# A change to a kernel

A Trainium2 kernel in Tile. Each change is traced through the code before it is run; then its result is given, and at the end why.

## The inputs

From the reference program:

~~~python
D_MODEL = 1024
BATCH = 1
SEQ = 1024
DEPTH = 1
GRID_W = 64
CTX_LEN = 256
D_SSD = D_MODEL
SSD_HEADDIM = 64
SSD_HEADS = D_SSD // SSD_HEADDIM
SSD_GROUPS = 4
SSD_HEADS_PER_GROUP = SSD_HEADS // SSD_GROUPS
SSD_STATE = 128
CONV_W = 5
CHUNK = 128
CONV_DIM = D_SSD + 2 * SSD_GROUPS * SSD_STATE
D_FOURIER = D_MODEL // 2
FOURIER_GROUPS = 4
FOURIER_CH = D_FOURIER // FOURIER_GROUPS
D_MIX = D_SSD + D_FOURIER
D_PROJ = D_SSD + CONV_DIM + 2 * SSD_HEADS + D_FOURIER
N_EXPERT_GROUPS = 4
EXPERTS_PER_GROUP = 8
N_EXPERTS = N_EXPERT_GROUPS * EXPERTS_PER_GROUP
TOP_K_INNER = 2
D_EXPERT = D_MODEL // 2
EXPERT_BLOCK = 128
EPS = 1e-6
kernel_name = 'hybrid_ssd_fourier_hmoe_dit_block'
_drawn_inputs = setup_inputs
def setup_inputs(seed: int = 0) -> dict:
    key = jax.random.key(seed)
    ks = jax.random.split(key, 26)
    f32 = jnp.float32
    def nrm(k, shape, scale):
        return jax.random.normal(k, shape, f32) * scale
    def gain(k, shape):
        return 1.0 + 0.05 * jax.random.normal(k, shape, f32)
    dt0 = jnp.exp(jax.random.uniform(ks[10], (DEPTH, 2, SSD_HEADS), f32,
                                     math.log(1e-3), math.log(1e-1)))
    dt_bias = dt0 + jnp.log(-jnp.expm1(-dt0))
    a_log = jnp.log(jax.random.uniform(ks[11], (DEPTH, 2, SSD_HEADS), f32, 1.0, 16.0))
    return {
        'x': nrm(ks[0], (BATCH, SEQ, D_MODEL), 1.0),
        'c': nrm(ks[1], (BATCH, D_MODEL), 1.0),
        'ctx': nrm(ks[2], (BATCH, CTX_LEN, D_MODEL), 1.0),
        'c_ctx': nrm(ks[3], (D_MODEL,), 1.0),
        'w_mod': nrm(ks[4], (DEPTH, D_MODEL, 6 * D_MODEL), D_MODEL ** -0.5),
        'b_mod': nrm(ks[5], (DEPTH, 6 * D_MODEL), 0.02),
        'norm1': gain(ks[6], (DEPTH, D_MODEL)),
        'w_in': nrm(ks[7], (DEPTH, D_MODEL, D_PROJ), D_MODEL ** -0.5),
        'conv_w': nrm(ks[8], (DEPTH, CONV_W, CONV_DIM), CONV_W ** -0.5),
        'conv_b': nrm(ks[9], (DEPTH, CONV_DIM), 0.02),
        'dt_bias': dt_bias,
        'a_log': a_log,
        'd_skip': gain(ks[12], (DEPTH, SSD_HEADS)),
        'ssd_norm': gain(ks[13], (DEPTH, D_SSD)),
        'w_four': nrm(ks[14], (DEPTH, FOURIER_GROUPS, FOURIER_CH, FOURIER_CH), FOURIER_CH ** -0.5),
        'w_out': nrm(ks[15], (DEPTH, D_MIX, D_MODEL), D_MIX ** -0.5),
        'norm2': gain(ks[16], (DEPTH, D_MODEL)),
        'w_rg': nrm(ks[17], (DEPTH, D_MODEL, N_EXPERT_GROUPS), D_MODEL ** -0.5),
        'b_rg': nrm(ks[18], (DEPTH, N_EXPERT_GROUPS), 0.01),
        'w_re': nrm(ks[19], (DEPTH, N_EXPERT_GROUPS, D_MODEL, EXPERTS_PER_GROUP), D_MODEL ** -0.5),
        'b_re': nrm(ks[20], (DEPTH, N_EXPERT_GROUPS, EXPERTS_PER_GROUP), 0.01),
        'w_eg': nrm(ks[21], (DEPTH, N_EXPERTS, D_MODEL, D_EXPERT), D_MODEL ** -0.5),
        'w_eu': nrm(ks[22], (DEPTH, N_EXPERTS, D_MODEL, D_EXPERT), D_MODEL ** -0.5),
        'w_ed': nrm(ks[23], (DEPTH, N_EXPERTS, D_EXPERT, D_MODEL), D_EXPERT ** -0.5),
        'final_norm': gain(ks[24], (D_MODEL,)),
    }
def setup_inputs(seed=0):
    import zlib
    import numpy as np
    out = dict(_drawn_inputs(seed))
    spreads = {}
    factors = {'d_skip': 5.047, 'b_rg': 3.161, 'b_re': 3.959}
    for name, (base, spread) in spreads.items():
        noise = np.random.default_rng([zlib.crc32(name.encode()), seed]).standard_normal(out[name].shape)
        drawn = base * np.exp(spread * noise) if base else spread * noise
        out[name] = jnp.asarray(drawn.astype(out[name].dtype))
    for name, factor in factors.items():
        out[name] = (out[name] * factor).astype(out[name].dtype)
    return out
~~~

## The kernel

This version passes the check below. Parts that the changes do not touch are left out, as marked.

~~~python
import itertools
from contextlib import ExitStack
import concourse.bass as bass
import concourse.tile as tile
from concourse import mybir
from concourse._compat import with_exitstack
F32 = mybir.dt.float32
F32R = mybir.dt.float32r
I32 = mybir.dt.int32
AF = mybir.ActivationFunctionType
ALU = mybir.AluOpType
AX = mybir.AxisListType
PSUM = bass.MemoryType.PSUM
DRAM = bass.MemoryType.DRAM
P = 128
D = 1024
KT = D // P
L = 1024
LC = 256
NQ = (L + LC) // P
NLAT = L // P
EPS = 1e-6
COL_XS, COL_B, COL_C, COL_DT, COL_F = 1024, 2048, 2560, 3072, 3104
# ... lines 24 to 31 stand in the diff
NRAW = 12
NPRE = (10, 12)
AHEAD = 2
NSPL = 4
# ... lines 36 to 38 left out
def block_kernel(ctx: ExitStack, tc: tile.TileContext, A):
    nc = tc.nc
    V, S, G, T = nc.vector, nc.scalar, nc.gpsimd, nc.tensor
    const = ctx.enter_context(tc.tile_pool(name="const", bufs=1))
    ps = ctx.enter_context(tc.tile_pool(name="ps", bufs=8, space=PSUM))
    dram = ctx.enter_context(tc.tile_pool(name="dram", bufs=1, space=DRAM))
# ... lines 45 to 47 left out
    def row_ap(ap, n, parts=P):
        return bass.AP(tensor=ap.tensor, offset=ap.offset, ap=[[0, parts], [1, n]])
    phase1 = ctx.enter_context(ExitStack())
    wctx = ctx.enter_context(ExitStack())
    stream = wctx.enter_context(tc.tile_pool(name="stream", bufs=2, side="right"))
    begin = ctx.enter_context(ExitStack())
    rows = begin.enter_context(tc.tile_pool(name="rows", bufs=1, side="right"))
    ident0 = rows.tile([P, P], F32, name="ident0")
    nc.scalar.dma_start(ident0, A["k_ident"])
# ... lines 57 to 61 left out
    rows_c = rows.tile([16, P], F32, name="rows_c")
    for i, nm in enumerate(("c", "c_ctx")):
        nc.scalar.dma_start(rows_c[8 * i:8 * i + 8, :],
                            bass.AP(tensor=A[nm].tensor, offset=A[nm].offset, ap=[[P, 8], [1, P]]))
    rows_a = rows.tile([P, P], F32, name="rows_a")
    r = 0
    for nm, n in (("norm1", 8), ("ssd_norm", 8), ("conv_b", 16), ("conv_w", 80), ("b_mod", 16)):
        src = A[nm]
# ... lines 70 to 72 left out
    cols = const.tile([P, 144], F32, name="cols")
# ... lines 74 to 92 left out
    neg_half = const.tile([P, 10], F32, name="neg_half")
    V.memset(neg_half, -0.5)
    ones = const.tile([P, P], F32, name="ones")
    V.memset(ones, 1.0)
    def rsqrt_mean(out, ssq, n, eps, pool):
        t = pool.tile([P, out.shape[1]], F32, name="rs_t", bufs=2)
        V.tensor_scalar(t, ssq, 1.0 / n, eps, op0=ALU.mult, op1=ALU.add)
        G.tensor_tensor(out, t, neg_half[:, : out.shape[1]], op=ALU.pow)
    nc.gpsimd.dma_start(sel4, A["k_sel4"])
    nc.gpsimd.dma_start(tri, A["k_tri"])
    dsk = const.tile([P, 8], F32, name="dsk")
    for j in range(2):
        nc.gpsimd.dma_start(dsk[64 * j:64 * j + 64, :],
                            bass.AP(tensor=A["d_skip"].tensor, offset=A["d_skip"].offset + j, ap=[[0, 64], [2, 8]]))
    x_in = A["x"][0]
    ctx_in = A["ctx"][0]
    w_mod = A["w_mod"][0]
    w_in = A["w_in"][0]
    main = phase1.enter_context(tc.tile_pool(name="main", bufs=1))
    amod = main.tile([P, 2, 8], F32, name="amod")
    bmod = main.tile([P, 2, 8], F32, name="bmod")
    h_hi = main.tile([P, KT, L], F32R, name="h_hi")
    h_lo = main.tile([P, KT, L], F32R, name="h_lo")
    four_d = dram.tile([4, P, L], F32, name="four_d")
    mod_d = dram.tile([4, D], F32, name="mod_d")
    H0_d = dram.tile([P, 4, 2, 256], F32, name="H0_d")
    order = [(c, P) for g in range(4) for c in (COL_XS + g * 256, COL_XS + g * 256 + P, COL_B + g * P)]
    order.append((COL_DT, 32))
# ... lines 121 to 123 left out
    for g in range(4):
        order += [(g * 256 + m * P, P) for m in range(2)]
        if g < 3:
            order += [(c, P) for c in group_cols(g + 1)]
    order += [(COL_F + g * P, P) for g in range(4)]
    ready = []
    nload = [0]
    def load_w():
        if nload[0] == len(order):
            return
        col, n = order[nload[0]]
        nload[0] += 1
        raw = stream.tile([P, KT, P], F32, name="w_raw")
        nc.sync.dma_start(raw[:, :, :n], w_in[:, col:col + n].rearrange("(k p) n -> p k n", p=P))
        hi = stream.tile([P, KT, P], F32R, name="w_hi")
        lo = stream.tile([P, KT, P], F32R, name="w_lo")
        S.activation(hi[:, :, :n], raw[:, :, :n], AF.Copy)
        G.tensor_tensor(lo[:, :, :n], raw[:, :, :n], hi[:, :, :n].bitcast(F32), op=ALU.subtract)
        ready.append((col, hi, lo))
    def next_w(col):
        if not ready:
            load_w()
        c, hi, lo = ready.pop(0)
        assert c == col
# ... lines 148 to 159 left out
    def hb(ap):
        return ap[:, :, None].to_broadcast([P, ap.shape[1], 64])
# ... lines 162 to 188 left out
    MW = 256
    def mod_rows(wp, slices, bufs=2, lag=1):
        def finish(s, acc, bm, n2):
            r, cs = s * MW // D, s * MW % D
            pt = bank((1, MW))
            T.matmul(pt, ones[:, 0:1], acc, start=True, stop=True)
            mr = wp.tile([1, MW], F32, name="mr")
            V.tensor_add(mr, pt, bm)
            if r == 2:
                V.scalar_tensor_tensor(mr, mr, 1.0, n2, op0=ALU.add, op1=ALU.mult)
            stores.append((mod_d[r:r + 1, cs:cs + MW], mr))
        prev, stores = [], []
        for s in slices:
            r, cs = s * MW // D, s * MW % D
# ... lines 203 to 270 left out
        S.activation(dhi, pt, AF.Identity, bias=bmod[:, j, k:k + 1], scale=amod[:, j, k:k + 1])
# ... lines 272 to 279 left out
    def mod_cols(n):
# ... lines 281 to 289 left out
        for i in range(KT):
            c0 = 16 * n + 2 * i
# ... lines 292 to 339 left out
    def latent_h():
        for hf in range(2):
# ... lines 342 to 345 left out
            for k in range(KT):
                if hf == 0 and k == 4:
                    norm_in(6, NQ)
                ts = slice(hf * 512, (hf + 1) * 512)
# ... lines 350 to 378 left out
    def dt_path(dp):
# ... lines 380 to 390 left out
        W = NQ * 32
# ... lines 392 to 400 left out
        S.activation(ex, ex, AF.Exp, scale=-1.0)
# ... lines 402 to 414 left out
        V.scalar_tensor_tensor(acc, acc, 2.0, sr, op0=ALU.add, op1=ALU.mult)
# ... lines 416 to 421 left out
        cs, tot = bank((P, W)), bank((P, W))
# ... lines 423 to 453 left out
    def context_states(cw):
        prev = None
        def finish(g, pss):
            h0 = cw.tile([P, 2, 256], F32, name="h0c")
            for d in range(2):
                V.tensor_mul(hv(h0[:, d, :]), hv(pss[0][:, d * 256:(d + 1) * 256]),
                             hb(dec[:, d, 1 if d == 0 else 0, 4 * g:4 * g + 4]))
                V.tensor_add(h0[:, d, :], h0[:, d, :], pss[1][:, d * 256:(d + 1) * 256])
            nc.sync.dma_start(H0_d[:, g], h0)
# ... lines 463 to 479 left out
    def proj_group(g, st):
# ... lines 481 to 483 left out
        for col, key in zip(group_cols(g), ("x0", "x1", "B", "C")):
# ... lines 485 to 487 left out
            dst = st["xs"][int(key[1])] if key[0] == "x" else st[key]
# ... lines 489 to 587 left out
    def ssd_group(g, st):
# ... lines 589 to 592 left out
        tok = gb.tile([P, NLAT, 384], F32, name="tok")
# ... lines 594 to 665 left out
        def gate(j, m):
# ... lines 667 to 669 left out
            ts = slice(j * 512, (j + 1) * 512)
# ... lines 671 to 676 left out
        last = NLAT - 1
# ... lines 678 to 721 left out
    begin.close()
    cwx.close()
    ga_ctx = ctx.enter_context(ExitStack())
    ga = ga_ctx.enter_context(tc.tile_pool(name="ga", bufs=1, side="right"))
    dtc = ctx.enter_context(ExitStack())
    dp = dtc.enter_context(tc.tile_pool(name="dtp", bufs=1))
    sp = dtc.enter_context(tc.tile_pool(name="csp", bufs=2))
    mdq = dtc.enter_context(tc.tile_pool(name="mdq", bufs=1))
    weave((chain(dt_path(dp), context_rest(), context_states(sp)), 38.0), (proj_group(0, sts[0]), 4 * TILE_W),
          (mod_rows(mdq, range(4, 12), 6, 2), 18.0))
    dtc.close()
    cstage.close()
    gb = ssd_ctx.enter_context(tc.tile_pool(name="gb", bufs=1))
    wk = ssd_ctx.enter_context(tc.tile_pool(name="wk", bufs=2))
    for g in range(4):
        nxt, w = [proj_z(g, sts[g])], 2
        if g < 3:
            nxt.append(proj_group(g + 1, sts[g + 1]))
# ... lines 740 to 744 left out
    ssd_ctx.close()
    phase1.close()
    late = ctx.enter_context(tc.tile_pool(name="late", bufs=1))
    g2row = late.tile([P, D], F32, name="g2row")
    NTAB = NE + NFIX + NX
# ... lines 750 to 755 stand in the diff
    iot = late.tile([P, NE], F32, name="iot")
# ... lines 757 to 763 stand in the diff
    gates = late.tile([P, NLAT, 2], F32, name="gates")
    base = late.tile([P, NLAT + 1, NE], F32, name="base")
    moe_ctx = ctx.enter_context(ExitStack())
    raw_pool = moe_ctx.enter_context(tc.tile_pool(name="raw", bufs=1))
    places_free = list(range(NRAW))
    def new_raw(shape, dt=F32):
        n = places_free.pop(0)
        return n, raw_pool.tile(shape, dt, name="e_raw", tag=f"e_raw{n}")
    phase2 = ctx.enter_context(ExitStack())
# ... lines 773 to 780 stand in the diff
    def load_wo(j, pool, tag, bufs, eng):
        n, k2 = j // 6, j % 6 * 2
        wo_raw[j] = pool.tile([P, 2, 512], F32, name="wo_raw", tag=tag, bufs=bufs)
        eng.dma_start(wo_raw[j], A["w_out"][0, k2 * P:(k2 + 2) * P, n * 512:(n + 1) * 512]
                      .rearrange("(k p) n -> p k n", p=P))
    def split_wo(j):
        w, raw = wo[j], wo_raw[j]
        if j % 6 < 4:
            for i in range(2):
                sn = sn_cols[:, j % 6 * 2 + i:j % 6 * 2 + i + 1]
                S.activation(w[:, 0, i], raw[:, i], AF.Copy, scale=sn)
                V.scalar_tensor_tensor(w[:, 1, i], raw[:, i], sn, w[:, 0, i].bitcast(F32), op0=ALU.mult,
                                       op1=ALU.subtract)
        else:
            S.activation(w[:, 0], raw, AF.Copy)
            V.tensor_tensor(w[:, 1], raw, w[:, 0].bitcast(F32), op=ALU.subtract)
    def tokens(g):
        edge, pab = specs.pop(g)
        ft = fo.tile([P, L], F32, name="ft", bufs=2)
# ... lines 800 to 832 left out
        G.tensor_tensor(mlo, mx, mhi.bitcast(F32), op=ALU.subtract)
# ... lines 834 to 836 left out
    def prep_rs(c):
        pr = bank((P, 1))
        T.matmul(pr, reds.pop(c), ones[:, 0:1], start=True, stop=True)
        rss[c] = opl.tile([P, 1], F32, name="rs")
        rsqrt_mean(rss[c], pr, D, 4 * EPS, opl)
# ... lines 842 to 868 left out
                load_ga(3 + i)
            yield 0.1
    weave((four_back(), 24.0), (prep_first(), 1.3))
# ... lines 872 to 877 stand in the diff
    nc.sync.dma_start(wr[:, :, 0:4], A["w_rg"][0].rearrange("(k p) g -> p k g", p=P))
    for g in range(4):
        nc.sync.dma_start(wr[:, :, 4 + 8 * g:12 + 8 * g], A["w_re"][0, g].rearrange("(k p) e -> p k e", p=P))
    br = op.tile([P, 36], F32, name="br")
    nc.sync.dma_start(br[:, 0:4], row_ap(A["b_rg"], 4))
    nc.sync.dma_start(br[:, 4:36], row_ap(A["b_re"], 32))
    mrows = op.tile([16, P], F32, name="mrows")
    nc.sync.dma_start(mrows, mod_d[1:3, :].rearrange("r (k p) -> (r k) p", p=P))
    def prep_four(c):
        split_mix(four_d, c, 4, ow)
        x1s[c] = ow.tile([P, D], F32, name="x1", bufs=3)
        return nc.sync.dma_start(x1s[c], x_in[c * P:(c + 1) * P, :])
    last_load = prep_four(0)
    for i in range(3, 6):
        load_wo(WO_ORDER[6 + i], ow, ("x1T", "x1T", "x1")[i - 3], (2, 2, 3)[i - 3], nc.sync)
# ... lines 893 to 896 left out
    for j, nm in ((0, "g1row"), (2, "a2row"), (1, "s2row")):
        row[j] = op.tile([P, D], F32, name=nm)
        with tc.issue_after(last_load.ins):
            nc.sync.dma_start(row[j], mod_d[j:j + 1, :].to_broadcast([P, D]))
# ... lines 901 to 903 left out
    def router_weights():
# ... lines 905 to 907 left out
        V.tensor_tensor(wra, wr, mcol[:, 8:16, None].to_broadcast([P, KT, 36]), op=ALU.mult)
        pt = bank((P, 36))
        for k in range(KT):
            T.matmul(pt, mcol[:, k:k + 1].to_broadcast([P, P]), wr[:, k, :], start=(k == 0), stop=(k == KT - 1))
        V.tensor_add(br, br, pt)
# ... lines 913 to 922 stand in the diff
    MT = 0.65
    def product(units):
        for c, n, part in units:
            if (c, 8) in mh:
                parts[c] = mh.pop((c, 8)) + mh.pop((c, 4))
                sq2s[c] = ow.tile([P, 2], F32, name="sq2", bufs=3)
            ks = range(8, 12) if part else range(0, 8)
            pt = acc[n, part] = bank()
            if (c, n, part) == (NLAT - 1, 1, 1):
                t = ow.tile([P, 512], F32, name="mixt")
                V.tensor_scalar_mul(t, acc[n, 0], rss[c])
                mix_in(c, slice(n * 512, (n + 1) * 512), t)
# ... lines 935 to 940 left out
            if part:
                cs = slice(n * 512, (n + 1) * 512)
                t = ow.tile([P, 512], F32, name="mixt")
                if (c, n, part) == (NLAT - 1, 1, 1):
                    for i in range(2):
                        ci = slice(n * 512 + i * 256, n * 512 + (i + 1) * 256)
# ... lines 947 to 949 left out
                else:
                    S.activation(t, acc[n, 0], AF.Copy, scale=rss[c])
                    V.tensor_add(t, t, pt)
                    mix_in(c, cs, t)
                S.activation(t, x1s[c][:, cs], AF.Square, accum_out=sq2s[c][:, n:n + 1])
    def second_norm(c):
        ts = slice(c * P, (c + 1) * P)
        x1, sq2 = x1s[c], sq2s[c]
# ... lines 958 to 960 left out
    def second_mod(c):
        ts = slice(c * P, (c + 1) * P)
        x1, sq2 = x1s[c], sq2s[c]
# ... lines 964 to 970 left out
    def turn(c, halves=(0, 1)):
        if 0 in halves:
            x1Ts[c] = ow.tile([P, KT, P], F32, name="x1T")
# ... lines 974 to 980 left out
    def router(c, halves=(0, 1)):
# ... lines 982 to 989 left out
        if c % 2 == 0:
            lgs[c // 2] = ow.tile([P, 2, 36], F32, name="lg")
        lg = lgs[c // 2]
        V.scalar_tensor_tensor(lg[:, c % 2], pt, sq2s[c][:, 1:2], br, op0=ALU.mult, op1=ALU.add)
    def rt(n, name):
        return ow.tile([P, 2, n], F32, name=name, bufs=1)
    def bc(ap, n):
        return ap.to_broadcast([P, 2, n])
    def io(n):
        return iot[:, None, 0:n].to_broadcast([P, 2, n])
    def first_max(vals, n, name):
        m = rt(1, name + "_m")
        V.tensor_reduce(m, vals, axis=AX.X, op=ALU.max)
        t = rt(n, name + "_t")
        V.tensor_tensor(t, vals, bc(m, n), op=ALU.is_lt)
        V.scalar_tensor_tensor(t, t, 64.0, io(n), op0=ALU.mult, op1=ALU.add)
# ... lines 1006 to 1011 stand in the diff
        lgg = lg[:, :, 0:4]
        mg, ig = first_max(lgg, 4, "fg")
        eg = rt(4, "eg")
# ... lines 1015 to 1017 left out
        V.tensor_reduce(pg, eg, axis=AX.X, op=ALU.add)
        V.reciprocal(pg, pg)
        og = rt(4, "og")
        V.tensor_tensor(og, io(4), bc(ig, 4), op=ALU.is_equal)
        sl4 = ow.tile([P, 2, 4, 8], F32, name="sl4", bufs=1)
        V.tensor_tensor(sl4, lg[:, :, 4:36].rearrange("p c (g e) -> p c g e", g=4),
                        og[:, :, :, None].to_broadcast([P, 2, 4, 8]), op=ALU.mult)
        sl = rt(8, "sl")
        V.tensor_reduce(sl, sl4.rearrange("p c g e -> p c e g"), axis=AX.X, op=ALU.add)
# ... lines 1027 to 1030 left out
        V.tensor_tensor(o1, io(8), bc(i1, 8), op=ALU.is_equal)
# ... lines 1032 to 1036 left out
        V.tensor_tensor(o2, io(8), bc(i2, 8), op=ALU.is_equal)
        zs = rt(1, "zs")
        V.tensor_reduce(zs, es, axis=AX.X, op=ALU.add)
        V.reciprocal(zs, zs)
        V.tensor_tensor(es, es, bc(zs, 8), op=ALU.mult)
        pj = rt(2, "pj")
        st8 = rt(8, "st8")
        for j, o in enumerate((o1, o2)):
            V.tensor_tensor(st8, es, o, op=ALU.mult)
            V.tensor_reduce(pj[:, :, j:j + 1], st8, axis=AX.X, op=ALU.add)
        ps2 = rt(1, "ps2")
        V.tensor_reduce(ps2, pj, axis=AX.X, op=ALU.add)
        V.reciprocal(ps2, ps2)
        V.tensor_tensor(ps2, ps2, pg, op=ALU.mult)
        V.tensor_tensor(gates[:, c0:c0 + 2, :], pj, bc(ps2, 2), op=ALU.mult)
# ... lines 1052 to 1054 left out
        ohr = oh[:, c0:c0 + 2]
# ... lines 1056 to 1060 left out
    def places(r):
        c0 = 2 * r
        ohr = oh[:, c0:c0 + 2]
        bothf = boths.pop(r).rearrange("p c e -> p (c e)")
# ... lines 1065 to 1067 left out
        for i in range(2):
            V.tensor_add(base[:, c0 + i + 1, :], base[:, c0 + i, :], pp[:, (2 + i) * NE:(3 + i) * NE])
        pos = rt(NE, "pos")
        V.tensor_add(pos, base[:, c0:c0 + 2, :], pp[:, 0:2 * NE].rearrange("p (c e) -> p c e", e=NE))
        pm = ow.tile([P, 2, 2, NE], F32, name="pm", bufs=1)
# ... lines 1073 to 1079 stand in the diff
        ohs = ow.tile([P, 2, 2, P], F32, name="ohs", bufs=1)
        for i in range(2):
            for j in range(2):
                V.tensor_scalar(ohs[:, i, j], iotp, posj[:, c0 + i, j:j + 1], None, op0=ALU.is_equal)
        slotp[r] = ohs, rv
    def tables_of(r):
        ohs, rv = slotp.pop(r)
# ... lines 1087 to 1095 left out
    w_g, w_u, w_d = A["w_eg"][0], A["w_eu"][0], A["w_ed"][0]
    def load_part(e, i):
        w = (w_g, w_u, w_d)[i // 2]
        w = w[e] if isinstance(e, int) else w[bass.ds(e, 1)].rearrange("o k n -> (o k) n")
        place, raw = new_raw([P, 4, 512])
        if i < 4:
            load = nc.sync.dma_start(raw, w.rearrange("(p k) n -> p k n", p=P)[:, i % 2 * 4:i % 2 * 4 + 4, :])
        else:
            load = nc.sync.dma_start(raw.rearrange("p (k j) n -> p k (j n)", j=2),
                                     w[i % 2 * 2 * P:(i % 2 + 1) * 2 * P, :].rearrange("(k p) n -> p k n", p=P))
        loads.append(load.ins)
        if len(loads) > AHEAD:
            tc.add_manual_dep(load.ins, loads[-1 - AHEAD].name,
                              mybir.DependencyInfo(mybir.DependencyClass.Sync, mybir.DependencyReason.DATA),
# ... lines 1110 to 1121 stand in the diff
        b, f, f2 = group
        return [(b, 0), (f, 0), (f, 1), (b, 1), (f2, 0), (f2, 1), (b, 2), (f, 2), (f2, 2)]
    seq = [(st, 2 * u + i) for g in groups for st, u in units_of(g) for i in range(2)]
    weights, regs = {}, {}
    def load_ahead(upto=NE, n=None):
        for j in range(len(weights), n or len(seq)):
            st, i = seq[j]
            if st >= upto or not places_free:
                break
            if st >= K0 and st not in regs:
                col = steps[st][0]
                regs[st] = nc.values_load(perm[0:1, col:col + 1], engines=[mybir.EngineType.SP], min_val=0,
                                          max_val=NE - 1)
            weights[st, i] = load_part(regs.get(st, st), i)
# ... lines 1136 to 1141 stand in the diff
    mid_c = [[(c, n, part) for n in range(2) for part in range(2)] for c in range(1, N1)]
    last_c = [(c, n, part) for n in range(2) for c in (N1, N1 + 1) for part in range(2)]
    def end_tile(c):
        second_norm(c)
        if c < NLAT - 1:
            second_mod(c)
        if c + 2 < NLAT:
# ... lines 1149 to 1151 left out
    def at(t, f, *args):
        tasks.append((t, f, args))
# ... lines 1154 to 1176 left out
    for i, dt in enumerate(itertools.chain(*(product(u) for u in (first_c, *mid_c, last_c)))):
        now += dt
        if i % 4 == 3:
            next(g2gen, None)
        while tasks and tasks[0][0] <= now + 0.01:
            _, f, args = tasks.pop(0)
            f(*args)
    second_norm(NLAT - 1)
# ... lines 1185 to 1188 left out
    nc.sync.dma_start(g2row, mod_d[3:4, :].to_broadcast([P, D]))
    load_ahead(K0, NPRE[0])
    turn(NLAT - 1, [1])
    router(NLAT - 1, [1])
    route(3)
    second_mod(NLAT - 1)
    load_ahead(K0, NPRE[1])
# ... lines 1196 to 1201 stand in the diff
    def tmp(shape, name, dt=F32):
        return mp.tile(shape, dt, name=name, bufs=1)
    def sums(row, name):
        t = tmp([P, 2, NE], name)
        V.tensor_copy(t[:, 0], row)
        for i, d in enumerate((1, 2, 4, 8, 16)):
            a, b = t[:, i % 2], t[:, (i + 1) % 2]
            V.tensor_copy(b[:, 0:d], a[:, 0:d])
            V.tensor_add(b[:, d:], a[:, d:], a[:, 0:NE - d])
        return t[:, 1]
# ... lines 1212 to 1224 stand in the diff
        V.scalar_tensor_tensor(key, base[0:NE, NLAT, :], float(NE), iot[0:NE], op0=ALU.mult, op1=ALU.subtract)
        V.tensor_scalar(key[:, 0:K0], iot[0:NE, 0:K0], -1.0, -float(NE), op0=ALU.mult, op1=ALU.add)
        kc, rc = tmp([NE, 1], "rk_kc"), tmp([NE, 1], "rk_rc")
        V.tensor_mul(t, key, eye)
        V.tensor_reduce(kc, t, axis=AX.X, op=ALU.add)
        V.tensor_scalar(t, key, kc, None, op0=ALU.is_gt)
        V.tensor_reduce(rc, t, axis=AX.X, op=ALU.add)
# ... lines 1232 to 1238 stand in the diff
        tt = tmp([NE, 2 * P], "rk_tt")
        V.tensor_copy(tt, pt)
        pp = bank((P, 3 * NE))
        T.matmul(pp[0:1, 2 * NE:], pc, pm, start=True, stop=True)
        for i in range(2):
            T.matmul(pp[:, i * NE:(i + 1) * NE], tt[:, i * P:(i + 1) * P], pm, start=True, stop=True)
# ... lines 1245 to 1250 stand in the diff
        for v, g in itertools.groupby([2 * P] * NFIX + ROWS[NFIX:]):
            m = len(list(g))
            V.memset(cap[:, r:r + m], float(v))
# ... lines 1254 to 1256 left out
        V.tensor_reduce(cc, cap, axis=AX.X, op=ALU.add)
        return rc, cc
    def more_tables(rc, cc):
        t = tmp
        NO = NFIX + NX
        pr = bank((P, 2 * NE))
        for i, c in enumerate((rc, cc)):
            T.matmul(pr[:, i * NE:(i + 1) * NE], c.to_broadcast([NE, P]), ident[0:NE, 0:NE], start=True, stop=True)
# ... lines 1265 to 1267 left out
        ovi = t([P, NE], "ovi", I32)
        V.tensor_sub(ov, base[:, NLAT, :], rk[:, 1])
        V.tensor_scalar_add(ovi, ov, 127.0)
        V.tensor_scalar(ovi, ovi, 7, None, op0=ALU.arith_shift_right)
        V.tensor_copy(ov, ovi)
        V.tensor_scalar_max(ov, ov, 0.0)
        inc = sums(ov, "rk_c2")
# ... lines 1275 to 1281 stand in the diff
        V.tensor_reduce(oc, cmp, axis=AX.X, op=ALU.add)
        yield
        po = bank((1, NX))
        T.matmul(po, oc, ident[0:NX, 0:NX], start=True, stop=True)
        oef = t([1, NX + 1], "oef")
        V.tensor_copy(oef[:, 0:NX], po)
        V.tensor_copy(oef[:, NX:], inc[0:1, NE - 1:NE])
        V.tensor_copy(noe, oef)
        yield
        N2 = NLAT * 2
# ... lines 1292 to 1294 left out
        for i, row in enumerate((rk[:, 0], rk[:, 1], ob)):
            x = t([P, N2], f"ovx{i}")
            V.tensor_tensor(om, ohn, row[:, None, :].to_broadcast([P, N2, NE]), op=ALU.mult)
            V.tensor_reduce(x[:, :, None], om, axis=AX.X, op=ALU.add)
            xs3.append(x)
            yield
        xr, xc, xo = xs3
        V.tensor_sub(xc, posj.rearrange("p c j -> p (c j)"), xc)
        bi, bf = t([P, N2], "ovbi", I32), t([P, N2], "ovbf")
        V.tensor_copy(bi, xc)
        V.tensor_scalar(bi, bi, 7, None, op0=ALU.arith_shift_right)
        V.tensor_copy(bf, bi)
        slot = t([P, N2], "ovsl")
        V.scalar_tensor_tensor(slot, bf, -128.0, xc, op0=ALU.mult, op1=ALU.add)
        xq, g2 = t([P, N2], "ovxq"), t([P, N2], "ovg2")
        V.scalar_tensor_tensor(xq, xo, NFIX + 1.0, bf, op0=ALU.add, op1=ALU.add)
        V.scalar_tensor_tensor(xq, bf, 0.0, xq, op0=ALU.is_ge, op1=ALU.mult)
        V.tensor_scalar(g2, xr, float(NFIX), None, op0=ALU.is_lt)
        V.scalar_tensor_tensor(g2, bf, -1.0, g2, op0=ALU.is_equal, op1=ALU.mult)
# ... lines 1314 to 1321 stand in the diff
        for m in range(0, N2, 4):
            px = bank((P, 2 * NO))
            for n in range(m, m + 4):
                ohx = mp.tile([P, NO], F32, name="ohx")
                V.tensor_scalar(ohx, iot[:, 0:NO], xq[:, n:n + 1], None, op0=ALU.is_equal)
                ohs = mp.tile([P, P], F32, name="ohs")
                V.tensor_scalar(ohs, iotp, slot[:, n:n + 1], None, op0=ALU.is_equal)
                rv = mp.tile([P, 2, NO], F32, name="rv")
                V.tensor_scalar_mul(rv[:, 0], ohx, tv[:, n:n + 1])
                V.tensor_scalar_mul(rv[:, 1], ohx, gf[:, n:n + 1])
                T.matmul(px, ohs, rv.rearrange("p a b -> p (a b)"), start=(n == m), stop=(n == m + 3))
            if m:
                V.tensor_add(acc, acc, px)
            else:
# ... lines 1336 to 1341 stand in the diff
        lo = mp.tile([P, 2, 512], F32R, name="e_lo", bufs=NSPL)
        w = raw[:, k:k + 2, :]
        S.activation(hi, w, AF.Copy)
        V.tensor_tensor(lo, w, hi.bitcast(F32), op=ALU.subtract)
        return hi, lo
    def kind_of(cols):
        return "three" if len(cols) > 1 else "two" if rows_of(cols[0]) in TWO else "one"
    def turned(src, kind, name, kt):
        n = src.shape[0]
        def new(part, m, dt):
            t = mp.tile([P, kt, P], dt, name=name + part, tag=name, bufs=XBUFS[name])
            return t.rearrange("p k t -> p (k t)")[:, 0:kt * m].rearrange("p (k t) -> p k t", t=m)
        whole = None
        if kind == "one":
            whole = new("w", n, F32)
        elif kind == "two":
# ... lines 1358 to 1361 left out
        for j in range(0, kt, 4):
            pt = bank((P, 4 * n))
            for i in range(4):
                T.transpose(pt[:, i * n:(i + 1) * n], src[:, (j + i) * P:(j + i + 1) * P], ident[:n, :n])
            pt = pt.rearrange("p (k t) -> p k t", t=n)
            if kind == "one":
# ... lines 1368 to 1371 left out
        return (whole,) if kind == "one" else (hi, lo, whole)
    def mm(out, kind, x, k, w, i, first, last):
        if kind == "one":
# ... lines 1375 to 1377 left out
        if kind == "three":
            T.matmul(out, xh[:, k, :], w[0][:, i, :], start=first, stop=False)
            T.matmul(out, xh[:, k, :], w[1][:, i, :], start=False, stop=False)
            T.matmul(out, xl[:, k, :], w[0][:, i, :], start=False, stop=last)
            return
        low = lambda: T.matmul(out[0:xh.shape[2]], xh[:, k, :], w[1][:, i, :], start=False, stop=False)
        if last:
            low()
        T.matmul(out, both[:, k, :], w[0][:, i, :], start=first, stop=last)
        if not last:
            low()
    def rows_bank(kind, x):
        return bank(((x[2] if kind == "two" else x[0]).shape[2], 512))
# ... lines 1391 to 1397 left out
    def half_up(kind, xs, st, i0, mid):
        pts = [rows_bank(kind, x) for x in xs]
        for k2 in range(0, KT, 2):
            part = i0 + k2 // 4
            raw = weights[st, part][1]
            w = raw[:, k2 % 4:k2 % 4 + 2, :] if kind == "one" else split(raw, k2 % 4)
            for x, pt in zip(xs, pts):
                for i in range(2):
                    mm(pt, kind, x, k2 + i, w, i, k2 + i == 0, k2 + i == KT - 1)
            if k2 % 4:
                done(st, part)
            if k2 == 4:
                mid()
        return pts
    def down(kind, cols, as_, st, mid):
        ys = [mp.tile([P, D], F32, name="e_y", bufs=2)[:rows_of(col)] for col in cols]
        pts = [[rows_bank(kind, a) for a in as_] for _ in range(2)]
        for k in range(4):
            raw = weights[st, 4 + k // 2][1]
            w = raw[:, k % 2 * 2:k % 2 * 2 + 2, :] if kind == "one" else split(raw, k % 2 * 2)
            for n in range(2):
                for a, pt in zip(as_, pts[n]):
                    mm(pt, kind, a, k, w, n, k == 0, k == 3)
            if k % 2:
                done(st, 4 + k // 2)
            if k == 1:
                mid()
        for n in range(2):
            ns = slice(n * 512, (n + 1) * 512)
            for col, y, pt in zip(cols, ys, pts[n]):
                m = rows_of(col)
# ... lines 1429 to 1437 stand in the diff
        return t
    def up_prod(t, pu):
        n = t.shape[0]
        a = mp.tile([P, 512], F32, name="e_a", tag="e_t", bufs=5)[:n]
        V.tensor_mul(a, t, folded(pu, a))
        return a
    class Expert:
        def __init__(self, st, cols):
            self.st, self.cols, self.kind = st, cols, kind_of(cols)
        def fetch(self):
            self.rows = [gather(c) for c in self.cols]
        def turn_x(self):
            self.xs = [turned(x, self.kind, "xe", KT) for x in self.rows]
        def turn_a(self):
            self.ats = [turned(a, self.kind, "ae", 4) for a in self.as_]
        def unit(self, u, mid):
            if u == 0:
                pg = half_up(self.kind, self.xs, self.st, 0, mid)
                self.ts = [up_gate(p, rows_of(c)) for p, c in zip(pg, self.cols)]
            elif u == 1:
# ... lines 1458 to 1468 stand in the diff
        regs[e] = nc.values_load(first[:, e:e + 1], engines=[mybir.EngineType.SP], min_val=0, max_val=NE - 1)
    load_ahead(K0)
    tables = more_tables(*rank_experts())
# ... lines 1472 to 1477 stand in the diff
            for _ in tables:
                pass
        for st in then:
            experts[st].fetch()
        units = units_of(group)
# ... lines 1483 to 1501 stand in the diff
            more_expert = Expert(NE + j, [col])
            more_expert.fetch()
            more_expert.turn_x()
            for u in range(3):
# ... lines 1506 to 1528 stand in the diff
    t = {}
    t["k_ident"] = np.eye(P, dtype=np.float32)
    le = (i[:, None] <= i[None, :])
    t["k_tri"] = np.stack([le, le.T], 1).astype(np.float32)
    t["k_sel4"] = np.tile(np.eye(2, dtype=np.float32), (2, 1))
    t["k_mask"] = (np.stack([~le, ~le.T], 1) * np.float32(-1e30)).astype(np.float32)
    n = np.arange(P)
    ang = 2 * np.pi * (n[:, None] * n[None, :] % P) / P
    t["k_dft"] = (np.stack([np.cos(ang), np.sin(ang)], 1) / np.sqrt(L * P)).astype(np.float32)
    n = np.arange(256)
    tab = np.zeros((4, 2, P, 256))
    for q, (f, odd) in enumerate(((np.cos, 0), (np.cos, 1), (np.sin, 0), (np.sin, 1))):
        tab[q] = f((2 * np.pi / L) * (n[:, None] * (2 * n[None, :] + odd) % L)).reshape(2, P, 256)
    t["k_tab"] = np.ascontiguousarray(tab.transpose(2, 0, 1, 3)).astype(np.float32)
    t["k_alt"] = np.where(n % 2 == 0, 1.0, -1.0).astype(np.float32)[None]
# ... lines 1544 to 1552 stand in the diff
        "d_skip", "ssd_norm", "w_four", "w_out", "norm2", "w_rg", "b_rg", "w_re", "b_re", "w_eg", "w_eu", "w_ed",
        "final_norm"]
def kernel(**inputs):
    import numpy as np
    import concourse.bacc as bacc
    from concourse.bass_utils import run_bass_kernel_spmd
    nc = bacc.Bacc("TRN2", target_bir_lowering=False, num_devices=1)
    arrays = {n: np.ascontiguousarray(inputs[n]) for n in _INS}
    arrays.update(_tables())
    A = {}
    feed = {}
    for n, a in arrays.items():
        feed[f"in_{n}"] = a
        A[n] = nc.dram_tensor(f"in_{n}", a.shape, mybir.dt.from_np(a.dtype), kind="ExternalInput").ap()
    A["out"] = nc.dram_tensor("out_0", (1, L, D), F32, kind="ExternalOutput").ap()
    with tile.TileContext(nc) as tc:
        block_kernel(tc, A)
    r = run_bass_kernel_spmd(nc, [feed], core_ids=[0])
    return r.results[0]["out_0"]
~~~

## The check

Each version is built for the chip and then run in the instruction-level simulator with its race detector on. The run must end, and the outputs must be finite and agree with the reference within bounds. A version can fail by a data race, a semaphore race, a deadlock, NaN or inf, wrong values, a read of memory that it has not written, or a refusal by the build. The simulator fills memory that was never written with NaN and refuses most reads of bytes that still belong to an earlier tile. Tile gives a tile its slot at its first write; tiles of one tag take their slots in the order in which the code first writes them, while other ready work may be reordered; a deadlock over slots is found when the kernel is built. The race detector takes semaphore waits and drains, with what follows from them, as order. Queue order serves between TensorE's matmuls and transposes, except in the row-tile case below; on another engine it does not order a compute instruction's write after an earlier compute instruction's read, whatever the distance. It also counts as data races, when nothing orders them, two engines on one PSUM bank and 32-partition quadrant, reads included; two matmuls from different row tiles of one tiling mode into one bank and quadrant; and two Pool instructions in which different Q7 cores both read or both write the same 16 partitions, the cores being counted from each operand's start partition. A wait on an engine's compute instruction covers its earlier compute instructions. Most reads of SBUF or PSUM bytes last written under another tensor's name are refused, padding included.

## Change 1, to the kernel above

~~~diff
--- before.py
+++ after.py
@@ -24,8 +24,9 @@
 NE = 32
 K0 = 2
 NFIX = 3
-BIG = (3, 4, 5, 0, 6, 7, 1, 8, 9, 2, 10, 11)
-FEW = (2, 1, 2, 1, 2, 1, 1, 2, 1, 1, 2, 2)
+BIG = (3, 4, 5, 0, 6, 7, 1, 8, 9, 2, 10)
+FEW = (2, 1, 2, 1, 2, 2, 1, 2, 1, 2, 2)
+LAST = 11
 ROWS = [128] * 8 + [96] * 4 + [64] * 12 + [32] * 6 + [128] * K0
 TWO = (64, 32)
 NX = 20
@@ -750,6 +751,7 @@
     gate_t = late.tile([P, NTAB], F32, name="gate_t")
     tabs = late.tile([P, 2 * NE], F32, name="tabs")
     idx_t = late.tile([P, NTAB], I32, name="idx_t")
+    idx_x = late.tile([P, NTAB], I32, name="idx_x")
     perm = late.tile([1, NE], I32, name="perm")
     first = late.tile([1, K0], I32, name="first")
     noe = late.tile([1, NX + 1], I32, name="noe")
@@ -757,7 +759,7 @@
     nc.scalar.dma_start(iot, A["k_iota"])
     iotp = late.tile([P, P], F32, name="iotp")
     nc.scalar.dma_start(iotp, A["k_iotp"])
-    sid = late.tile([P, 2, NLAT + 1], F32, name="sid")
+    sid = late.tile([P, 2, 2 * NLAT], F32, name="sid")
     nc.scalar.dma_start(sid, A["k_tok"])
     oh = late.tile([P, NLAT, 2, NE], F32, name="oh")
     posj = late.tile([P, NLAT, 2], F32, name="posj")
@@ -773,8 +775,9 @@
     opl = phase2.enter_context(tc.tile_pool(name="opl", bufs=2))
     fo_ctx = ctx.enter_context(ExitStack())
     fo = fo_ctx.enter_context(tc.tile_pool(name="fo", bufs=1, side="right"))
-    xb = dram.tile([L + P, D], F32, name="xb")
-    hb2 = dram.tile([L + P, D], F32, name="hb2")
+    xb = dram.tile([L, D], F32, name="xb")
+    hb2 = dram.tile([L, D], F32, name="hb2")
+    yb = dram.tile([2 * L, D], F32, name="yb")
     wo = [new_raw([P, 2, 2, 512], F32R)[1] for _ in range(NRAW)]
     places_free.extend(range(NRAW))
     wo_raw = {}
@@ -872,6 +875,8 @@
     fo_ctx.close()
     ga_ctx.close()
     wctx.close()
+    xgp = moe_ctx.enter_context(tc.tile_pool(name="xgp", bufs=1, side="right"))
+    xgs = [xgp.tile([P, D], F32, name=f"xg{i}") for i in range(2)]
     op = phase2.enter_context(tc.tile_pool(name="op", bufs=1, side="right"))
     ow = phase2.enter_context(tc.tile_pool(name="ow", bufs=2, side="right"))
     wr = op.tile([P, KT, 36], F32, name="wr")
@@ -913,10 +918,8 @@
     strict = op.tile([P, P], F32, name="strict")
     V.tensor_sub(strict, tri[:, 0, :], ident)
     V.memset(base[:, 0, :], 0.0)
-    zero = ow.tile([P, D], F32, name="zero", tag="x1T")
-    G.memset(zero, 0.0)
-    nc.scalar.dma_start(xb[L:L + P, :], zero)
-    nc.scalar.dma_start(hb2[L:L + P, :], zero)
+    for t in xgs:
+        G.memset(t, 0.0)
     def mix_in(c, cs, t):
         V.tensor_mul(t, t, g1row[:, cs])
         V.tensor_add(x1s[c][:, cs], x1s[c][:, cs], t)
@@ -1006,6 +1009,8 @@
         ix = rt(1, name + "_i")
         V.tensor_reduce(ix, t, axis=AX.X, op=ALU.min)
         return m, ix
+    def token_rows(cs):
+        V.tensor_scalar(idx_x[:, cs], idx_t[:, cs], 4 * L - 1 - L, None, op0=ALU.bitwise_and)
     def route(r):
         c0 = 2 * r
         lg = lgs.pop(r)
@@ -1073,7 +1078,7 @@
         V.tensor_tensor(pm, ohr, pos[:, :, None, :].to_broadcast([P, 2, 2, NE]), op=ALU.mult)
         V.tensor_reduce(posj[:, c0:c0 + 2, :], pm, axis=AX.X, op=ALU.add)
         tv = rt(2, "tv")
-        V.tensor_tensor(tv, sid[:, 0, c0:c0 + 2, None].to_broadcast([P, 2, 2]), posj[:, c0:c0 + 2, :], op=ALU.subtract)
+        V.tensor_tensor(tv, sid[:, 0, 2 * c0:2 * c0 + 4].rearrange("p (c j) -> p c j", j=2), posj[:, c0:c0 + 2, :], op=ALU.subtract)
         rv = ow.tile([P, 2, 2, 2, NE], F32, name="rv", bufs=1)
         V.tensor_tensor(rv[:, :, :, 1], ohr, gates[:, c0:c0 + 2, :, None].to_broadcast([P, 2, 2, NE]), op=ALU.mult)
         V.tensor_tensor(rv[:, :, :, 0], ohr, tv[:, :, :, None].to_broadcast([P, 2, 2, NE]), op=ALU.mult)
@@ -1110,12 +1115,18 @@
                               reason="loads in flight")
         return place, raw
     steps = [[NE - K0 + e] for e in range(K0)]
+    steps_last = NE - 1
     groups = [list(range(K0))]
-    few = iter(range(len(BIG), NE - K0))
+    few = iter(range(LAST + 1, NE - K0))
     for r, m in zip(BIG, FEW):
         groups.append(list(range(len(steps), len(steps) + 1 + m)))
         steps += [[r, NE + r] if r < NFIX else [r]] + [[next(few)] for _ in range(m)]
+    groups.append([len(steps)])
+    steps.append([LAST])
+    assert len(steps) == NE
     def units_of(group):
+        if len(group) == 1:
+            return [(group[0], u) for u in range(3)]
         if len(group) == 2:
             b, f = group
             return [(b, 0), (f, 0), (b, 1), (f, 1), (b, 2), (f, 2)]
@@ -1136,6 +1147,8 @@
     def done(st, i):
         places_free.append(weights[st, i][0])
         load_ahead()
+        if len(weights) == len(seq):
+            load_fins()
     CW = 24 * MT
     N1 = NLAT - 2
     first_c = [(0, n, part) for part in range(2) for n in range(2)]
@@ -1196,6 +1209,7 @@
     places(3)
     tables_of(3)
     V.tensor_scalar(idx_t[:, NE - K0:NE], tabs[:, 0:K0], sid[:, 1, 0:1], None, op0=ALU.add)
+    token_rows(slice(NE - K0, NE))
     V.tensor_copy(gate_t[:, NE - K0:NE], tabs[:, NE:NE + K0])
     phase2.close()
     mp = moe_ctx.enter_context(tc.tile_pool(name="moe", bufs=2))
@@ -1212,13 +1226,15 @@
     def rows_of(col):
         return ROWS[col] if col < NE else P
     last_gather = [None]
-    def gather(col):
-        n = rows_of(col)
-        xg = mp.tile([P, D], F32, name="xg", bufs=3)
-        i = G.indirect_dma_start(out=xg[:n], out_offset=None, in_=hb2,
-                                 in_offset=bass.IndirectOffsetOnAxis(ap=idx_t[:n, col:col + 1], axis=0))
+    taken = itertools.count()
+    def rows_at(src, idx, n, last=L - 1):
+        xg = xgs[next(taken) % len(xgs)]
+        i = G.indirect_dma_start(out=xg[:n], out_offset=None, in_=src, bounds_check=last, oob_is_err=False,
+                                 in_offset=bass.IndirectOffsetOnAxis(ap=idx[:n], axis=0))
         last_gather[0] = i.ins
         return xg[:n]
+    def gather(col):
+        return rows_at(hb2, idx_x[:, col:col + 1], rows_of(col))
     def rank_experts():
         eye = ident[0:NE, 0:NE]
         key, t = tmp([NE, NE], "rk_k"), tmp([NE, NE], "rk_t")
@@ -1232,7 +1248,7 @@
         pm = tmp([NE, NE], "rk_p")
         V.tensor_scalar(pm, iot[0:NE], rc, None, op0=ALU.is_equal)
         pc = tmp([NE, 1], "rk_pc")
-        V.tensor_scalar_add(pc, sid[0:NE, 1, 0:1], -float(L))
+        V.tensor_scalar_add(pc, sid[0:NE, 1, 0:1], -2.0 * L)
         pt = bank((NE, 2 * P))
         for i in range(2):
             T.transpose(pt[:, i * P:(i + 1) * P], tabs[:, i * NE:(i + 1) * NE], ident)
@@ -1245,6 +1261,7 @@
         n = NE - K0
         V.tensor_copy(perm, pp[0:1, 2 * NE:])
         V.tensor_scalar(idx_t[:, 0:n], pp[:, 0:n], sid[:, 1, 0:1], None, op0=ALU.add)
+        token_rows(slice(0, n))
         V.tensor_copy(gate_t[:, 0:n], pp[:, NE:NE + n])
         cap = tmp([NE, NE], "rk_cap")
         r = 0
@@ -1275,7 +1292,7 @@
         ob = t([P, NE], "ob")
         V.tensor_sub(ob, inc, ov)
         cmp, oc, pj = t([NX, NE], "cmp"), t([NX, 1], "oc"), t([NX, 1], "opj")
-        V.tensor_scalar_add(pj, sid[0:NX, 1, 0:1], -float(L))
+        V.tensor_scalar_add(pj, sid[0:NX, 1, 0:1], -2.0 * L)
         V.tensor_scalar(cmp, ob[0:NX], pj, None, op0=ALU.is_le)
         V.scalar_tensor_tensor(cmp, inc[0:NX], pj, cmp, op0=ALU.is_gt, op1=ALU.mult)
         V.tensor_mul(cmp, cmp, iot[0:NX])
@@ -1314,8 +1331,7 @@
         V.scalar_tensor_tensor(g2, xr, 1.0, g2, op0=ALU.add, op1=ALU.mult)
         V.scalar_tensor_tensor(xq, xq, -1.0, g2, op0=ALU.add, op1=ALU.add)
         tv = t([P, N2], "ovtv")
-        V.tensor_tensor(tv.rearrange("p (c j) -> p c j", j=2), sid[:, 0, 0:NLAT, None].to_broadcast([P, NLAT, 2]),
-                        slot.rearrange("p (c j) -> p c j", j=2), op=ALU.subtract)
+        V.tensor_sub(tv, sid[:, 0], slot)
         yield
         gf = gates.rearrange("p c j -> p (c j)")
         acc = t([P, 2 * NO], "ovacc")
@@ -1336,6 +1352,7 @@
                 V.tensor_copy(acc, px)
             yield
         V.tensor_scalar(idx_t[:, NE:], acc[:, 0:NO], sid[:, 1, 0:1], None, op0=ALU.add)
+        token_rows(slice(NE, NTAB))
         V.tensor_copy(gate_t[:, NE:], acc[:, NO:])
     def split(raw, k):
         hi = mp.tile([P, 2, 512], F32R, name="e_hi", bufs=NSPL)
@@ -1429,9 +1446,12 @@
                 V.scalar_tensor_tensor(y[:, ns], folded(pt, y[:, ns]), gate_t[:m, col:col + 1], g2row[:m, ns],
                                        op0=ALU.mult, op1=ALU.mult)
         return list(zip(cols, ys))
-    def add_rows(col, y):
-        G.indirect_dma_start(out=xb, out_offset=bass.IndirectOffsetOnAxis(ap=idx_t[:rows_of(col), col:col + 1], axis=0),
-                             in_=y, in_offset=None, compute_op=ALU.add)
+    def put_rows(dst, idx, col, y, last):
+        return G.indirect_dma_start(
+            out=dst, out_offset=bass.IndirectOffsetOnAxis(ap=idx[:rows_of(col), col:col + 1], axis=0), in_=y,
+            in_offset=None, bounds_check=last, oob_is_err=False)
+    def keep_rows(col, y):
+        put_rows(yb, idx_t, col, y, 2 * L - 1)
     def up_gate(pg, n):
         t = mp.tile([P, 512], F32, name="e_t", bufs=5)[:n]
         S.activation(t, folded(pg, t), AF.Silu)
@@ -1458,11 +1478,15 @@
                 pu = half_up(self.kind, self.xs, self.st, 2, mid)
                 self.as_ = [up_prod(t, p) for t, p in zip(self.ts, pu)]
             else:
-                for col, y in down(self.kind, self.cols, self.ats, self.st, mid):
-                    add_rows(col, y)
+                self.ys = down(self.kind, self.cols, self.ats, self.st, mid)
+                if self.st != steps_last:
+                    for col, y in self.ys:
+                        keep_rows(col, y)
     experts = [Expert(st, cols) for st, cols in enumerate(steps)]
     for st in groups[0]:
         experts[st].fetch()
+    xgs.append(mp.tile([P, D], F32, name="xg", bufs=1))
+    V.memset(xgs[-1], 0.0)
     for e in range(K0):
         with tc.issue_after(last_gather[0]):
             G.memset(first[:, e:e + 1], e)
@@ -1472,6 +1496,57 @@
     load_ahead()
     for st in groups[0]:
         experts[st].turn_x()
+    out = A["out"][0]
+    fin_x, fin_y, stores = {}, {}, []
+    fn = []
+    def norm_rows(src, n):
+        o = mp.tile([P, D], F32, name="fin_o", tag="e_hi", bufs=NSPL)[:n]
+        sq2 = mp.tile([P, 2], F32, name="fsq")
+        S.activation(o, src, AF.Square, accum_out=sq2[:n, 0:1])
+        t = mp.tile([P, 1], F32, name="fin_t")[:n]
+        V.tensor_scalar(t, sq2[:n, 0:1], 1.0 / D, EPS, op0=ALU.mult, op1=ALU.add)
+        G.tensor_tensor(sq2[:n, 1:2], t, neg_half[:n, 0:1], op=ALU.pow)
+        V.scalar_tensor_tensor(o, src, sq2[:n, 1:2], fn[0][:n], op0=ALU.mult, op1=ALU.mult)
+        return o
+    def load_fin(c):
+        place, raw = new_raw([P, 2, D])
+        if c < NLAT:
+            nc.sync.dma_start(raw, xb[c * P:(c + 2) * P].rearrange("(c p) n -> p c n", p=P))
+            fin_x[c], fin_x[c + 1] = raw[:, 0], raw[:, 1]
+        else:
+            nc.sync.dma_start(raw, yb.rearrange("(j t) n -> t j n", j=2)[(c - NLAT) * P:(c - NLAT + 1) * P])
+            fin_y[c - NLAT] = raw, place
+    def load_fins():
+        if not fn and not todo_first:
+            fn.append(mp.tile([P, D], F32, name="fn", tag="e_lo", bufs=NSPL))
+            nc.sync.dma_start(fn[0], row_ap(A["final_norm"], D))
+        while places_free and fin_todo and (fin_todo[0] < NLAT or not todo_first):
+            load_fin(fin_todo.pop(0))
+    todo_first = [True]
+    fin_todo = [*range(0, NLAT, 2), *range(NLAT, 2 * NLAT)]
+    def fin(c):
+        y, place = fin_y.pop(c)
+        x = fin_x.pop(c)
+        V.tensor_add(x, x, y[:, 0])
+        V.tensor_add(x, x, y[:, 1])
+        places_free.append(place)
+        load_fins()
+        stores.append(nc.scalar.dma_start(out[c * P:(c + 1) * P, :], norm_rows(x, P)))
+    def other_rows(col):
+        n = rows_of(col)
+        V.tensor_scalar(idx_o, idx_t[:, col:col + 1], L, None, op0=ALU.bitwise_xor)
+        x = rows_at(xb, idx_x[:, col:col + 1], n)
+        V.tensor_add(x, x, rows_at(yb, idx_o, n, 2 * L - 1))
+        return x
+    def finish(col, y, s):
+        V.tensor_add(s, s, y)
+        put = put_rows(out, idx_x, col, norm_rows(s, rows_of(col)), L - 1)
+        for st in stores:
+            tc.add_manual_dep(put.ins, st.ins.name,
+                              mybir.DependencyInfo(mybir.DependencyClass.Sync, mybir.DependencyReason.DATA),
+                              reason="rows written before")
+        stores[:] = [put]
+    idx_o = late.tile([P, 1], I32, name="idx_o")
     for n, group in enumerate(groups):
         then = groups[n + 1] if n + 1 < len(groups) else []
         if any(len(steps[st]) > 1 for st in then):
@@ -1483,19 +1558,35 @@
         at_mid = {}
         for st in group:
             u = units.index((st, 1)) + 1
-            at_mid.setdefault(u, []).append(experts[st].turn_a)
+            if then:
+                at_mid.setdefault(u, []).append(experts[st].turn_a)
         for i, st in enumerate(then):
             at_mid.setdefault(max(len(units) - len(group) + i - 1, 0), []).append(experts[st].turn_x)
         for i, (st, u) in enumerate(units):
             def mid():
                 for f in at_mid.get(i, []):
                     f()
+                if not then:
+                    for c in ((0,), (3, 4), (5, 6))[u]:
+                        fin(c)
+            if not then and u == 2:
+                experts[st].turn_a()
             experts[st].unit(u, mid)
             if n or i > 2:
                 next(tables, None)
-    n_more = nc.values_load(noe[0:1, NX:NX + 1], min_val=0, max_val=NX)
+            if not then and u == 0:
+                fin(1)
+                fin(2)
+                s = other_rows(LAST)
+        if len(then) == 1:
+            todo_first.clear()
+            load_fins()
+            n_more = nc.values_load(noe[0:1, NX:NX + 1], min_val=0, max_val=NX)
+    fin(7)
     def more(j):
         with tc.If(n_more > j):
+            if j == 0:
+                keep_rows(*experts[-1].ys[0])
             e = nc.values_load(noe[0:1, j:j + 1], min_val=0, max_val=NE - 1)
             col = NE + NFIX + j
             weights.update({(NE + j, i): load_part(e, i) for i in range(6)})
@@ -1506,23 +1597,11 @@
                 if u == 2:
                     more_expert.turn_a()
                 more_expert.unit(u, lambda: None)
+            finish(*more_expert.ys[0], other_rows(col))
             if j + 1 < NX:
                 more(j + 1)
+    finish(*experts[-1].ys[0], s)
     more(0)
-    moe_ctx.close()
-    fp = ctx.enter_context(tc.tile_pool(name="fin", bufs=NLAT))
-    fn = fp.tile([P, D], F32, name="fn", bufs=1)
-    nc.scalar.dma_start(fn, row_ap(A["final_norm"], D))
-    for c in range(NLAT):
-        ts = slice(c * P, (c + 1) * P)
-        xo = fp.tile([P, D], F32, name="xo")
-        nc.sync.dma_start(xo, xb[ts, :])
-        o = fp.tile([P, D], F32, name="o")
-        sq2 = fp.tile([P, 2], F32, name="fsq")
-        S.activation(o, xo, AF.Square, accum_out=sq2[:, 0:1])
-        rsqrt_mean(sq2[:, 1:2], sq2[:, 0:1], D, EPS, fp)
-        V.scalar_tensor_tensor(o, xo, sq2[:, 1:2], fn, op0=ALU.mult, op1=ALU.mult)
-        nc.scalar.dma_start(A["out"][0, ts, :], o)
 def _tables():
     import numpy as np
     i = np.arange(P)
@@ -1544,9 +1623,9 @@
     t["k_iota"] = np.tile(np.arange(NE, dtype=np.float32), (P, 1))
     t["k_iotp"] = np.tile(np.arange(P, dtype=np.float32), (P, 1))
     p = np.arange(P, dtype=np.float32)[:, None]
-    tok = np.zeros((P, 2, NLAT + 1), np.float32)
-    tok[:, 0, :NLAT] = np.arange(NLAT) * P + p - L
-    tok[:, 1] = L + p
+    tok = np.zeros((P, 2, 2 * NLAT), np.float32)
+    tok[:, 0] = np.arange(2 * NLAT) // 2 * P + p + np.arange(2 * NLAT) % 2 * L - 2 * L
+    tok[:, 1] = 2 * L + p
     t["k_tok"] = tok
     return t
 _INS = ["x", "c", "ctx", "c_ctx", "w_mod", "b_mod", "norm1", "w_in", "conv_w", "conv_b", "dt_bias", "a_log",
~~~

### Trace

1. Hunks in order.
   - `BIG`/`FEW` shortened; `LAST = 11`.
   - `idx_x`, wider `sid`. `xb`/`hb2` lose their dump rows; `yb` [2L, D] is new.
   - Pool `xgp` with two `xgs` tiles, zeroed by Pool. The zero rows are removed.
   - `token_rows` added. `tv` gains j·L, and the bases become 2L.
   - `steps`/`groups` gain a final group of one. `done` may call `load_fins`.
   - `gather` cycles through `xgs` instead of allocating `xg`, bufs=3.
   - The accumulating scatter becomes a plain scatter to `yb`.
   - A third `xgs` tile comes from `mp`.
   - New final norm (`fin`, `other_rows`, `finish`), woven into the last group. The old tail is removed.
   - `_tables` follows.

2. Indices. For choice j of token t at place p, the table holds t + 1024j − 2048 − p. Adding 2048 + p gives t + 1024j. An empty place gives 2048 + p. The mask is 4096 − 1 − 1024 = 3071, every low bit but bit 10, so `idx_x` is t for both choices and 2048 + p when empty. The latter exceeds `L - 1` and is skipped under `oob_is_err=False`. Xor with 1024 gives the other choice's row; empty becomes 3072 + p, above 2047, and is also skipped. The `pj` and `pc` offsets become −2048, matching `tok[:, 1] = 2 * L + p`. Both bit operations read and write int32 on VectorE in SBUF, where raw-bit mode is exact. The arithmetic holds.

3. Counts. `BIG` has 11 entries, ranks 0 to 10. The sum of `FEW` is 2+1+2+1+2+2+1+2+1+2+2 = 18, and `range(12, 30)` has 18 ranks. Steps: 2 + 11 + 18 + 1 = 32, as the assertion asks. The single group yields (31,0), (31,1), (31,2), so `seq` keeps 192 entries.

4. Places in `raw`. Before the last group its weights hold 6 of 12 places and the four `xb` pairs hold 4, leaving 2 for `yb` blocks 0 and 1. In unit 0, `done` for part 0 frees one place (block 2) before `mid` at k2 = 4 runs `fin(0)`, which frees another (block 3). Part 1 then admits block 4; `fin(1)` and `fin(2)` admit 5 and 6. In unit 1 part 2 admits block 7 before `fin(3)`, `fin(4)`. Each `fin_y.pop(c)` finds its entry. Eight places are free afterwards, enough for six parts in `more`.

5. Borrowed tags. `fn` takes an `e_lo` slot and keeps it; `fin_o` takes `e_hi`. Could `split` want them? Rank 11 has `ROWS[11]` = 96, not in `TWO`, with one column, so its kind is "one" and it uses raw weights. The overflow experts have 128 rows, also "one". `fn` is first made after `todo_first.clear()`, so four live slots are not demanded again by `split`.

6. Stores to `out`. The `fin` stores are issued from ACT and the scatter in `finish` from Pool. DMA queues give no order between them, but `finish` adds a Sync dependency on each entry of `stores` and then leaves only its own put there, so later scatters chain. Row overwrites are therefore ordered.

7. `yb` before it is full. Rank 11's rows reach `yb` only through `keep_rows(*experts[-1].ys[0])` inside `more`, yet `fin` loads every block earlier. Those rows of `yb` have never been written, so `fin` computes garbage, possibly NaN, for the tokens of rank 11 and of the overflow tables. `finish` later replaces exactly those rows of `out`: `s` is `xb` plus the other choice's row, plus `y`. Where the other choice is also in overflow, `more` writes again. Final outputs can thus be finite, but the intermediate read is a real exposure under a simulator that fills unwritten memory with NaN. It stays open as a second suspicion.

8. The gather ring. Old code allocated a fresh `xg` per gather, so Tile protected a tile until its reader ran. The new line is `xg = xgs[next(taken) % len(xgs)]`: the same tile object is written again, and Tile orders that write after earlier accesses in program order only. A reader traced later sees the new bytes. So the question is how many gathers precede the first `turn_x`.
   The loop does `for st in then: experts[st].fetch()` for the whole next group, and `turn_x` sits in `at_mid`, reached afterwards. At that time `len(xgs)` is 3, the third having been appended after the two fetches of group 0.
   First trips: rank 3, FEW 2: three one-column experts, three gathers. Rank 4, FEW 1: two.
   Rank 0 (index 3) has columns `[0, 32]` and FEW 1: 2 + 1 = 3. Rank 1 (index 6): again 3.
   Index 9: `BIG[9]` = 2 and `FEW[9]` = 2. The lead step is `[2, 34]` as 2 < `NFIX`, with two further steps: four gathers into three tiles.

9. Follow index 9. Its small ranks start after 2+1+2+1+2+2+1+2+1 = 14, so they are ranks 26 and 27, with `ROWS` 32 each. The order is column 2 into tile a, 34 into b, 26 into c, 27 into a again. `self.rows` of the lead expert still names tile a. When its `turn_x` transposes column 2, the first rows of a, up to 32, hold the tokens of rank 27. Only gathers for empty places are skipped, so every live place of rank 27 replaces one of rank 2's.
   Does anything turn column 2 between the first and fourth gather? `fetch` only gathers, and nothing else stands between. The old table had FEW 1 at rank 2, so three buffers served all four NFIX-related groups.
   Consequently rank 2's expert computes on the wrong tokens in those places, while `gate_t` and `idx_t` still name rank 2's own tokens. The results are finite and land in `yb` under the correct rows, to be summed into `out`. Tile orders each overwrite after earlier accesses, so neither a race nor a deadlock arises from it.

10. Remaining places. In `other_rows`, `s` and the partner row take two successive ring tiles, and `s` is consumed by `finish` before `more(0)`; inside `more` three gathers use three tiles. These are clean. Space: phase 2 grows by 8 KiB for `xgp`, and the full total cannot be formed from the printed lines.

11. Weighing. The ring overwrite in group index 9 is certain on every schedule, needing only one token in rank 27, and changes up to 32 token rows by a whole expert contribution. The unwritten `yb` rows of step 7 are the rival: they would show as NaN on the way if the simulator objects to values that are later replaced, and would be met first then. Since `finish` rewrites those rows before the end, the stronger forecast is finite outputs that differ from the reference.

Verdict before the run: it gives wrong values (chance of passing: 4 in 100).

### Result

The version deadlocked.

~~~text
DeadlockException: Deadlock detected!
Tile e_y_12829 (needed by I-12757, BassTileConditionalBlock from kernel.py::1587) is waiting for a slot of tag 'e_y' (without tag= or offset=, a tile's tag is its name) of pool 'moe' (bufs=2); only 1 of that tag's slots is held (by e_y_12593), but this control-flow block can't start until as many are free as its body uses.
If the tiles on a line above must be live at the same time, raise bufs= for their tag or give some of them another tag.
  line 1647, in kernel: with tile.TileContext(nc) as tc:
~~~

## Trying a fix

The message says that the conditional block of `with tc.If(n_more > j)` needs `e_y_12829` and cannot start until as many slots of `e_y` are free as its body uses. Of the two slots, `e_y_12593` holds one, likely rank 11's result. With `j == 0` the block's first line, `keep_rows(*experts[-1].ys[0])`, is that tile's last reader, so its slot is released only after that outermost block, while a block nested in it waits for the slot. That added line is the fault. The scatter can stand before the block.

The trace found two more faults, mended too: `FEW` gives index 9 four gathers for three `xgs` tiles (step 9), so one rank moves to index 8, and `yb` is read before rank 11's rows are written (step 7), so it starts as zeros.

~~~diff
--- before.py
+++ after.py
@@ -26,5 +26,5 @@
 NFIX = 3
 BIG = (3, 4, 5, 0, 6, 7, 1, 8, 9, 2, 10)
-FEW = (2, 1, 2, 1, 2, 2, 1, 2, 1, 2, 2)
+FEW = (2, 1, 2, 1, 2, 2, 1, 2, 2, 1, 2)
 LAST = 11
 ROWS = [128] * 8 + [96] * 4 + [64] * 12 + [32] * 6 + [128] * K0
@@ -921,4 +921,6 @@
     for t in xgs:
         G.memset(t, 0.0)
+    for c in range(2 * NLAT):
+        nc.scalar.dma_start(yb[c * P:(c + 1) * P, :], xgs[0])
     def mix_in(c, cs, t):
         V.tensor_mul(t, t, g1row[:, cs])
@@ -1586,6 +1588,4 @@
     def more(j):
         with tc.If(n_more > j):
-            if j == 0:
-                keep_rows(*experts[-1].ys[0])
             e = nc.values_load(noe[0:1, j:j + 1], min_val=0, max_val=NE - 1)
             col = NE + NFIX + j
@@ -1602,4 +1602,5 @@
                 more(j + 1)
     finish(*experts[-1].ys[0], s)
+    keep_rows(*experts[-1].ys[0])
     more(0)
 def _tables():
~~~

With the scatter traced before `more(0)`, both `e_y` slots can be released before the block starts. `FEW` still sums to 18, and no group gathers more than three times, so 32 steps remain. The zero writes precede every scatter to `yb` in program order, so Tile orders them. The block's other tags may hide another slot shortage: `fn` keeps one `e_lo` slot, but the overflow experts split nothing. Left-out lines and a race in the final scatters remain possible; passing is more likely than not. Chance of passing: 66 in 100.

The patched version passed the check.

The build ends and the patched version passes the simulator; it was not run on a chip. The patch cures the deadlock. It gives up the conditional scatter: rank 11's rows now go to `yb` even when `n_more` is 0. By the message's rule, giving the last expert's tile a tag that the block does not use would also let the block start, if the space allows. The patched version holds the new `FEW` and the zero writes together, so its pass proves neither hunk.

## Why change 1 failed

The deciding rule comes from the message, as it puts it for this block: it can't start until as many slots of `e_y` are free as its body uses. `more_expert.unit` reaches `down` inside each block of the nest, so each body asks for `e_y`, and the outermost one also reads the old tile. Only one of the two slots was held and the block still could not start, so its body must count for both: the nested `more(j + 1)` brings further calls of `down` into it.

Before the change `add_rows(col, y)` followed `down` directly, so no `e_y` tile lived into the block.

On a chip. The build stops while the instructions are being ordered, so no program exists and nothing reaches a chip.

The trace in hindsight. Step 7 quoted `keep_rows(*experts[-1].ys[0])` inside `more` but followed only the `yb` rows, not the life of the tile it reads. Step 10 then called the inside of `more` clean after counting the gather ring alone. That `e_y` would be free was assumed; `bufs=2` in `down`, the `If`, and the reader inside it showed the cycle.

The read of unwritten `yb` rows in step 7 follows from the code. Step 11 set it behind because `finish` rewrites the rows, but the check lists a read of unwritten memory as a failure in itself. The patched version fills all 2048 rows with zeros first. The zeros remove that read, and through `fin` they reach only rows of `out` that a later `finish` replaces.

Step 9's overwrite (four gathers, three tiles) also follows from the code, and the patched version removes it. The first run stopped in the build, so step 11's forecast that the overwrite would put the outputs past the bounds is not shown. Step 9's remark on "all four NFIX-related groups" is wrong: `NFIX` is 3, so three groups hold a two-column expert.

To carry over. When a change moves the last reader of a tile into a `tc.If` block, check whether the block's body also takes slots of that tile's tag. The tile keeps its slot until the block has run, so for a block nested in it that does not read the tile, the slots left beside it must be as many as the nested body uses, or the nested block never starts.
